# A change to a kernel

A Trainium2 kernel in Tile. Each change is traced through the code before it is run; then its result is given, and at the end why.

## The inputs

From the reference program:

~~~python
D_MODEL = 1024
BATCH = 1
SEQ = 512
DEPTH = 2
N_MEM = 256
XA_HEADS = 4
XA_HD = D_MODEL // XA_HEADS
W_A = D_MODEL
H_A = 8
HD_A = W_A // H_A
CONV_A = 4
C_RG = 8.0
W_B = D_MODEL // 2
POOL_WINDOWS = (2, 4, 8, 16)
G_B = len(POOL_WINDOWS)
HD_B = W_B // G_B
IN_AB = 2 * W_A + W_B
OUT_AB = W_A + W_B
CONV_C = 31
D_FF = 3 * D_MODEL
CONV_F = 3
EPS = 1e-6
N_EVEN = (DEPTH + 1) // 2
N_ODD = DEPTH // 2
kernel_name = "hybrid_rglru_pool_conformer_xattn_convffn"
~~~

The reference program's inputs, by name, type and shape:

~~~text
x: float32 [1, 512, 1024]
mem: float32 [1, 256, 1024]
ab_norm: float32 [1, 1024]
ab_w_in: float32 [1, 1024, 2560]
a_conv_w: float32 [1, 4, 1024]
a_conv_b: float32 [1, 1024]
a_gate_x_w: float32 [1, 8, 128, 128]
a_gate_x_b: float32 [1, 1024]
a_gate_a_w: float32 [1, 8, 128, 128]
a_gate_a_b: float32 [1, 1024]
a_lambda: float32 [1, 1024]
b_group_w: float32 [1, 4, 128, 128]
b_group_b: float32 [1, 512]
b_scale: float32 [1, 512]
ab_w_out: float32 [1, 1536, 1024]
c_norm: float32 [1, 1024]
c_w_pw1: float32 [1, 1024, 2048]
c_b_pw1: float32 [1, 2048]
c_dw_w: float32 [1, 31, 1024]
c_dw_b: float32 [1, 1024]
c_ln_g: float32 [1, 1024]
c_ln_b: float32 [1, 1024]
c_w_pw2: float32 [1, 1024, 1024]
c_b_pw2: float32 [1, 1024]
xa_norm: float32 [2, 1024]
xa_mem_norm: float32 [2, 1024]
xa_wq: float32 [2, 1024, 1024]
xa_wk: float32 [2, 1024, 1024]
xa_wv: float32 [2, 1024, 1024]
xa_wo: float32 [2, 1024, 1024]
f_norm: float32 [2, 1024]
f_w_up: float32 [2, 1024, 6144]
f_dw_w: float32 [2, 3, 3072]
f_dw_b: float32 [2, 3072]
f_w_down: float32 [2, 3072, 1024]
final_norm: float32 [1024]
~~~

## The kernel

This version passes the check below. Parts that the changes do not touch are left out, as marked.

~~~python
# ... lines 1 to 4 stand in the diff
from concourse import mybir
from concourse._compat import with_exitstack
from concourse.masks import make_identity
F32 = mybir.dt.float32
F32R = mybir.dt.float32r
AF = mybir.ActivationFunctionType
ALU = mybir.AluOpType
P = 128
T = 512
H = T // 2
D = 1024
C = D // P
M = 256
HEADS = 4
D_FF = 3 * D
CF = D_FF // P
# ... lines 21 to 29 stand in the diff
N_POOL = [4] * 7 + [0]
LAG = 5
KE = 4
ORDER = (0, 4, 1, 5, 2, 6, 3, 7)
B11, B21, B22, D1, N2, T3, T4 = range(7)
WINDOWS = (2, 4, 8, 16)
_PARAMS = [
    ("xa_mem_norm", 2 * C), ("ab_norm", C), ("a_conv_w", 4 * C), ("a_conv_b", C), ("a_gate_x_b", C), ("a_gate_a_b", C),
    ("a_lambda", C), ("b_group_b", 4), ("b_scale", 4), ("c_norm", C), ("c_b_pw1", 2 * C),
    ("c_dw_w", (TAPS - 4 * min(PE_GROUPS)) * C), ("c_dw_b", C), ("c_ln_g", C), ("c_ln_b", C), ("c_b_pw2", C),
    ("xa_norm", 2 * C), ("f_norm", 2 * C), ("f_dw_w", 6 * CF),
    ("f_dw_b", 2 * CF), ("final_norm", C), ("c_dw_pe", 32 * C),
]
_COL = {}
_n = 0
for _name, _w in _PARAMS:
# ... lines 46 to 75 stand in the diff
        uid[0] += 1
        return f"{s}_{uid[0]}"
    def act_r():
        return act.tile([P, T], F32R, tag="act", name=nm("act"))
    def act_f():
        return act.tile([P, T], F32, tag="act", name=nm("actf"))
    def big_f():
        return Room.pool.tile([P, 2 * T], F32, tag="big", name=nm("big"))
    def big_r():
        return Room.pool.tile([P, 2 * T], F32R, tag="big", name=nm("bigr"))
    def tmp_f(n=T):
        return tmp.tile([P, n], F32, tag="tmp", name=nm("tmp"))
    def main_ps():
        return psum.tile([P, T], F32, tag="mm", name=nm("mm"))
    def aux_ps():
        return aux.tile([P, T], F32, tag="aux", name=nm("aux"))
    wide = [True, 0]
    def mm_ps():
        wide[1] += 1
# ... lines 95 to 131 stand in the diff
            hi = wp.tile([P, D], F32R, tag="whi", name=nm("whi"))
            lo = wp.tile([P, D], F32R, tag="wlo", name=nm("wlo"))
            n = D // parts
            for i in range(0, D, n):
                split(raw[:, i : i + n], hi[:, i : i + n], lo[:, i : i + n], eng)
        return hi, lo
    def split(src, hi=None, lo=None, eng=None):
        hi = act_r() if hi is None else hi
        lo = act_r() if lo is None else lo
        A.activation(hi, src, AF.Copy)
        (eng or V).tensor_tensor(lo, src, hi.bitcast(F32), op=ALU.subtract)
# ... lines 143 to 151 stand in the diff
            hi, lo, i = hi[i // T], lo[i // T], i % T
        return hi[:, i : i + n], lo[:, i : i + n]
    class Norm:
        due = None
        def __init__(self, gain):
            self.gain, self.x, self.ss, self.n = gain, [None] * C, None, 0
        def feed(self, c):
            g = col(self.gain[0], self.gain[1] + c)
            hi, lo = act_r(), act_r()
            A.activation(hi, X[c], AF.Copy, scale=g)
            self.last = V.scalar_tensor_tensor(lo, X[c], g, hi.bitcast(F32), op0=ALU.mult, op1=ALU.subtract)
            self.x[c] = (hi, lo)
            sq = tmp_f()
            A.activation(sq, X[c], AF.Square)
            if self.ss is None:
# ... lines 167 to 174 left out
    class Forms:
        def __init__(self, gain):
            self.gain, self.x, self.ss, self.n, self.raw = gain, [None] * 4, None, 0, [None] * C
        def feed(self, c):
# ... lines 179 to 182 left out
            hi, lo = self.x[j]
# ... lines 184 to 211 left out
        def form(self, f, j):
            hi, lo = self.x[j]
            return hi[:, f], lo[:, f]
    class Scaled:
        def __init__(self, gain):
            self.gain, self.x, self.ss = gain, [None] * C, None
# ... lines 218 to 223 left out
        def scale(self):
            self.r = spread_scale(self.ss, onesf)
        def split(self, c):
            f = act_f()
            V.scalar_tensor_tensor(f, X[c], col(self.gain[0], self.gain[1] + c), self.r, op0=ALU.mult, op1=ALU.mult)
            self.x[c] = split(f)
    def mean_all(s, n=T):
        hi, lo = split(s, act_r()[:, :n], act_r()[:, :n])
        ps = stat_ps()
        PE.matmul(ps[:, :n], ones, hi, start=True, stop=False)
        PE.matmul(ps[:, :n], ones, lo, start=False, stop=True)
        return ps
    def rstd(s, n=T, keep=False):
        return scale_of(mean_all(s, n), n, keep)
    def quarters(ps, xs):
# ... lines 239 to 246 stand in the diff
        A.activation(f, ps, AF.Copy)
        PE.matmul(out, fourth, f, start=True, stop=True)
        return out
    def scale_of(ps, n=T, keep=False):
        sd = tmp_f(n)
        A.activation(sd, ps[:, :n], AF.Sqrt, bias=eps)
        r = small.tile([P, n], F32, tag="rs" if keep else "r", name=nm("r"), bufs=1 if keep else 2)
        V.reciprocal(r, sd)
        return r
    def spread_scale(s, weight):
        ps = stat_ps()
        for j in range(4):
            PE.matmul(ps[:, j : j + 1], s[:, j * P : (j + 1) * P], weight[:, :1], start=True, stop=True)
        rt = small.tile([P, 4], F32, tag="rtok", name=nm("rtok"), bufs=2)
        A.activation(rt, ps[:, :4], AF.Sqrt, bias=eps)
        V.reciprocal(rt, rt)
# ... lines 263 to 268 left out
        PE.matmul(out, unit, d, start=True, stop=True)
        return out
    def project(w, i, xs):
        ps = mm_ps()
        for k in range(C):
            mm3(ps, blk(w, k * P), xs[k], k == 0, k == C - 1)
        if Norm.due:
            Norm.due.r = rstd(Norm.due.ss)
            Norm.due = None
        return ps
    def project_all(ws, xs):
        ps = [mm_ps() for _ in ws]
        for k in range(C):
            for w, p in zip(ws, ps):
                mm3(p, blk(w, k * P), xs[k], k == 0, k == C - 1)
        return ps
    class Memory:
        r = rt = None
        def __init__(self, layer, eng=None, load=True):
            self.layer, self.eng = layer, eng
            self.m = [big_f(), big_f()]
# ... lines 290 to 296 stand in the diff
                at = slice(j * M, (j + 1) * M)
                g = col("xa_mem_norm", self.layer * C + h * 4 + j)
                A.activation(hi[:, at], self.m[h][:, at], AF.Copy, scale=g)
                V.scalar_tensor_tensor(
                    lo[:, at], self.m[h][:, at], g, hi[:, at].bitcast(F32), op0=ALU.mult, op1=ALU.subtract
                )
            self.xs[h] = hi, lo
        def outputs(self):
            self.k = [(big_r(), big_r()) for _ in range(2)]
            self.v = [(big_r(), big_r()) for _ in range(2)]
        def stats(self):
            sq = [self.m[0], self.m[1]]
            for h in range(2):
                A.activation(sq[h], self.m[h], AF.Square)
            s = sq[0]
            V.tensor_tensor(s, s, sq[1], op=ALU.add)
# ... lines 313 to 321 left out
        def chunk(self, c, at=0, n=M):
# ... lines 323 to 335 left out
        def values(self, nh, ready=()):
            ps = [mm_ps(), mm_ps()]
            for kp in range(4):
                w = ready[kp] if kp < len(ready) else self.piece(nh * 4 + kp)
                for i in range(2):
                    k = 2 * kp + i
                    for kc in range(2):
                        mm3(ps[kc], self.chunk(k, kc * P, P), blk(w, i * T, T), k == 0, k == C - 1)
            if Memory.rt is None:
                self.stats()
            for kc in range(2):
                hi, lo = blk(self.v[kc], nh * T, T)
                r = Memory.rt[:, kc : kc + 1]
                A.activation(hi, ps[kc], AF.Copy, scale=r)
                V.scalar_tensor_tensor(lo, ps[kc], r, hi.bitcast(F32), op0=ALU.mult, op1=ALU.subtract)
    def attention(layer, norm, mem, nxt):
        q, o, es, ps, acc = [None] * C, [None] * C, {}, {}, {}
# ... lines 353 to 357 left out
        def scores(h):
            es[h] = []
            for half in range(2):
# ... lines 361 to 374 left out
                for j in range(2):
                    A.activation(
                        e[:, j * M : (j + 1) * M], ps[:, j * M : (j + 1) * M], AF.Exp,
                        bias=mx[:, j : j + 1], scale=1.0 / 16.0, accum_out=sm[:, j : j + 1],
# ... lines 379 to 434 left out
        for n in range(3):
            back(n, range(6, C))
        for n in range(3, C):
# ... lines 438 to 459 stand in the diff
                load(p[:, 1], gate[:, T:])
                load(p[:, 0], value[:, T:])
                load(s1, value[:, :T])
                load(a11, gate[:, :T])
                load(a12, gate[:, T:])
                load(a22, value[:, T:])
                G.dma_start(s3, value[:, :T], accum_op=ALU.add)
# ... lines 467 to 473 stand in the diff
        def up(c):
            w = weights(c)
            x, wps, yps = aux_ps()[:, :H], main_ps()[:, :H], main_ps()[:, :H]
            def product(ps, a, f, first, last):
# ... lines 478 to 484 stand in the diff
            product(x, "a11", B11, True, False)
            copy(s1, x)
            product(wps, "s1", D1, True, False)
# ... lines 488 to 497 left out
            g = tmp.tile([P, T + 4], F32, tag="h", name=nm("h"), bufs=3)[:, 2:]
            G.memset(g[:, :2], 0.0)
            V.tensor_tensor(g[:, 2 + H :], wps, s2, op=ALU.add)
            V.tensor_tensor(g[:, 2 : 2 + H], yps, s1, op=ALU.add)
            V.tensor_tensor(g[:, 2:], g[:, 2:], norm.r, op=ALU.mult)
            y = tmp_f()
            dw = lambda j: col("f_dw_w", (layer * 3 + j) * CF + c)
            A.activation(y, g[:, 2:], AF.Identity, scale=dw(2), bias=col("f_dw_b", layer * CF + c))
            for j in (1, 0):
                V.scalar_tensor_tensor(y, g[:, j : j + T], dw(j), y, op0=ALU.mult, op1=ALU.add)
            A.activation(y, y, AF.Gelu_apprx_tanh)
            G.tensor_tensor(y, y, norm.r, op=ALU.mult)
            G.tensor_tensor(s5, s5, s3, op=ALU.subtract)
            V.scalar_tensor_tensor(y[:, :H], x, -1.0, y[:, :H], op0=ALU.mult, op1=ALU.mult)
# ... lines 512 to 527 stand in the diff
                    for k in range(GC):
                        mm3(ps, blk(w, k * 2 * P + i * P), ys[g * GC + k], k == 0, k == GC - 1)
                    V.tensor_tensor(X[n], X[n], ps, op=ALU.add)
                    if g == NG - 1:
                        nxt.feed(n)
        for g in range(NG):
# ... lines 534 to 538 left out
        if nxt:
            mem = Memory(1)
            mem.operand(0)
            mem.operand(1)
            mem.outputs()
# ... lines 544 to 548 left out
    def finish(y):
        w = [load_w(I["wdown"][(2 * NG - 1) * (C // 2) + j]) for j in range(C // 2)]
        for t, n_t in ((0, 2 * P), (2 * P, 2 * P)):
            blocks = n_t // P
            ss, st, gained = None, stat_ps(), []
            for n in range(C):
# ... lines 555 to 567 left out
                gained.append(g)
            for j in range(blocks):
                for s, first in ((ss, True), (sq, False)):
                    PE.matmul(st[:, j : j + 1], s[:, j * P : (j + 1) * P], onesf[:, :1], start=first, stop=not first)
            r = small.tile([P, 4], F32, tag="rtok", name=nm("rtok"), bufs=2)
            A.activation(r[:, :blocks], st[:, :blocks], AF.Sqrt, bias=eps)
            V.reciprocal(r[:, :blocks], r[:, :blocks])
            for j in range(blocks):
                o = big_f()
                for h in range(2):
                    ps = mm_ps() if j else aux_ps()
                    for c in range(4):
                        PE.transpose(ps[:, c * P : (c + 1) * P], gained[4 * h + c][:, j * P : (j + 1) * P], ident)
                    half = o[:, h * T : (h + 1) * T]
                    if h:
# ... lines 583 to 589 stand in the diff
        def load_in(kind, c):
            at = {"gate": 0, "rec": C, "pool": 2 * C}[kind]
            return load_w(I["win"][at + c])
        def rec(c, xr):
            ps = project(load_in("rec", c), c, norm.x)
            A.activation(xr, ps, AF.Identity, scale=col("a_conv_w", 3 * C + c), bias=col("a_conv_b", c))
            for s in (1, 2, 3):
                V.scalar_tensor_tensor(
                    xr[:, s:], ps[:, : T - s], col("a_conv_w", (3 - s) * C + c), xr[:, s:], op0=ALU.mult, op1=ALU.add
                )
            return split(xr)
        def gates(b, xr, xs):
            if b % 2 == 0:
                gw[b // 2] = load_w(I["wgates"][b // 2])
# ... lines 604 to 611 left out
            for i in range(2):
                at, c = slice(i * T, (i + 1) * T), 2 * b + i
# ... lines 614 to 616 left out
            for i in range(2):
                at = slice(i * T, (i + 1) * T)
# ... lines 619 to 623 left out
            for i in range(2):
                at = slice(i * T, (i + 1) * T)
# ... lines 626 to 635 left out
        def pool(g):
# ... lines 637 to 641 left out
            s, step = z, 1
            while step < w:
                new = tmp_f(T + 16)
                at = 2 * step - 1
                G.tensor_tensor(new[:, at:], s[:, at:], s[:, at - step : T + 16 - step], op=ALU.add)
                s, step = new, 2 * step
# ... lines 648 to 665 left out
        def sm8():
            return small.tile([P, C], F32, tag="sm8", name=nm("sm8"))
        nl, e, s, s2, acc = sm8(), sm8(), sm8(), sm8(), sm8()
        V.tensor_scalar(nl, lam, -1.0, None, op0=ALU.mult)
        V.tensor_tensor(e, lam, nl, op=ALU.max)
        A.activation(e, e, AF.Exp, scale=-1.0)
        V.tensor_scalar(s, e, 2.0, None, op0=ALU.add)
        V.reciprocal(s, s)
        V.tensor_tensor(s, s, e, op=ALU.mult)
        V.tensor_tensor(s2, s, s, op=ALU.mult)
# ... lines 676 to 678 left out
        V.scalar_tensor_tensor(acc, acc, 1.0, s, op0=ALU.add, op1=ALU.mult)
        V.tensor_scalar(nl, nl, 0.0, None, op0=ALU.max)
        lc = small.tile([P, C], F32, tag="lc", name="lc", bufs=1)
        V.scalar_tensor_tensor(lc, acc, 2.0, nl, op0=ALU.mult, op1=ALU.add)
# ... lines 683 to 686 left out
        at = _COL["a_gate_x_b"]
# ... lines 688 to 731 left out
        wide[0] = False
    def conformer(norm, nxt, mem, parked):
        fold = small.tile([P, 32], F32, tag="fold", name="fold", bufs=1)
        V.tensor_reduce(fold, ident.rearrange("p (a b) -> p a b", b=4), axis=mybir.AxisListType.X, op=ALU.add)
        hs, outs = [None] * C, []
        def gate(c, psb):
            b = tmp_f()
            A.activation(b, psb, AF.Sigmoid, bias=col("c_b_pw1", C + c))
            return b
        def pieces(c):
            return load_w(I["pw1"][C + c], V if c == 2 else G), load_w(I["pw1"][c], G)
        def glu(c, w):
            b = gate(c, project(w[0], c, norm.x))
            gated(c, b, project(w[1], c, norm.x))
        def gated(c, b, psa):
            h = tmp.tile([P, T + 4], F32, tag="h", name=nm("h"), bufs=3)
            G.memset(h[:, :4], 0.0)
# ... lines 749 to 758 stand in the diff
        def spread(c):
            n = 4 * PE_GROUPS[c]
            taps[c] = big_f()[:, : n * 32].rearrange("p (a b) -> p a b", b=32)
            first = _COL["c_dw_pe"] + c * 32
            w = par[:, first : first + n]
            G.tensor_tensor(
                taps[c], fold.unsqueeze(1).broadcast_to([P, n, 32]), w.unsqueeze(2).broadcast_to([P, n, 32]), op=ALU.mult
            )
        def conv_pe(c):
            accs[c] = aux_ps()
            def tile(g, j):
                s = 4 * g
                return PE.matmul(
# ... lines 772 to 782 stand in the diff
            first = 4 * PE_GROUPS[c]
            for s in range(first, first + N_POOL[c]):
                if s == first:
                    G.memset(z[:, :s], 0.0)
                    A.activation(z[:, s:], h[:, : T - s], AF.Copy, scale=tap(s, c))
                else:
                    f = tmp_f()
                    A.activation(f[:, s:], h[:, : T - s], AF.Copy, scale=tap(s, c))
                    G.tensor_tensor(z[:, s:], z[:, s:], f[:, s:], op=ALU.add)
            for i, s in enumerate(range(first + N_POOL[c], TAPS)):
                V.scalar_tensor_tensor(ps[:, s:], h[:, : T - s], tap(s, c), ps[:, s:], op0=ALU.mult, op1=ALU.add)
                if i == LAG and pend:
                    merge(*pend.pop())
            if pend:
                merge(*pend.pop())
            pend.append((c, z, ps))
        def merge(c, z, ps):
            if N_POOL[c]:
                V.scalar_tensor_tensor(z, ps, col("c_dw_b", c), z, op0=ALU.add, op1=ALU.add)
            else:
                A.activation(z, ps, AF.Identity, bias=col("c_dw_b", c))
            outs.append(z)
            if c % 4 == 3:
                quarters(mu, outs)
        pend, taps = [], [None] * C
        accs = [None] * C
        w = [load_w(I["pw1"][n]) for n in (C, 0, C + 1, 1)]
# ... lines 810 to 820 stand in the diff
        gated(0, gate(0, ps[0]), ps[1])
        gated(1, gate(1, ps[2]), project(w[3], 1, norm.x))
        mu = stat_ps()
        w = pieces(2)
        for c in range(C):
# ... lines 826 to 831 left out
            elif 1 < c < C - 1:
                glu(c + 1, w)
                if c < C - 2:
                    w = pieces(c + 2)
# ... lines 836 to 842 stand in the diff
                mem.eng = G
# ... lines 844 to 850 stand in the diff
                V.tensor_tensor(outs[c], outs[c], mean, op=ALU.subtract)
                sqs.append(tmp_f())
                A.activation(sqs[c], outs[c], AF.Square)
                if c % 4 == 3:
                    quarters(var, sqs)
            f = tmp_f()
            A.activation(f, var, AF.Copy)
            r = spread_scale(f, fourth)
            xs = []
            for c in range(C):
                V.tensor_tensor(outs[c], outs[c], r, op=ALU.mult)
# ... lines 862 to 868 stand in the diff
            for n in range(KE + 1, C):
                mem.keys(n)
        wide[0] = True
        def finish(n, ps):
            V.scalar_tensor_tensor(X[n], ps, col("c_b_pw2", n), X[n], op0=ALU.add, op1=ALU.add)
            nxt.feed(n)
        w = [load_w(I["pw2"][n]) for n in range(3)]
        for n, ps in enumerate(project_all(w, xs)):
            finish(n, ps)
        for n in range(3, C):
            finish(n, project(load_w(I["pw2"][n], G), n, xs))
        wide[0] = False
# ... lines 881 to 894 stand in the diff
    ready.append(load_w(raw=raw[1]))
    mem.outputs()
    mem.values(0, ready)
    for c in range(C):
        n0.feed(c)
    mem.values(1)
    n0.scale()
    for n in range(C):
        mem.keys(n)
# ... lines 904 to 906 left out
    mixer(n0, n1)
    attention(0, n1, mem, n2)
    mem, parked = ffn(0, n2, n3)
# ... lines 910 to 915 stand in the diff
def _pairs(w, rows):
    k, n = w.shape
    g = k // (rows * P)
    return w.reshape(g, rows, P, n // (2 * P), 2 * P).transpose(0, 3, 2, 1, 4).reshape(g, n // (2 * P), P, rows * 2 * P)
def _layout(inputs):
    a = {k: np.asarray(v) for k, v in inputs.items()}
    params = []
    w = np.concatenate([np.zeros((1, D), np.float32), a["c_dw_w"][0]])[::-1].reshape(8, 4, C, 4, 32)[:, ::-1]
    a["c_dw_w"] = a["c_dw_w"][:, : TAPS - 4 * min(PE_GROUPS)]
    a["c_dw_pe"] = w.transpose(2, 0, 3, 4, 1)
    for name, width in _PARAMS:
        params.append(a[name].reshape(width, P).T)
    wout = a["ab_w_out"][0]
    wout = np.concatenate([wout[: D // 2], wout[D:], wout[D // 2 : D]], axis=0)
    wv = a["xa_wv"].reshape(2, 4, 2, P, 2, T).transpose(0, 4, 1, 3, 2, 5).reshape(2 * C, P, D)
# ... lines 931 to 953 left out
def kernel(**inputs):
# ... lines 955 to 957 left out
    arrays, args = {}, {}
    for name, a in _layout(inputs).items():
        a = np.ascontiguousarray(a)
        arrays[f"in_{name}"] = a
        args[name] = nc.dram_tensor(f"in_{name}", a.shape, mybir.dt.from_np(a.dtype), kind="ExternalInput").ap()
# ... lines 963 to 967 left out
~~~

## The check

Each version is built for the chip and then run in the instruction-level simulator with its race detector on. The run must end, and the outputs must be finite and agree with the reference within bounds. A version can fail by a data race, a semaphore race, a deadlock, NaN or inf, wrong values, a read of memory that it has not written, or a refusal by the build. The simulator fills memory that was never written with NaN and refuses most reads of bytes that still belong to an earlier tile. Tile gives a tile its slot at its first write; tiles of one tag take their slots in the order in which the code first writes them, while other ready work may be reordered; a deadlock over slots is found when the kernel is built.

## Change 1, to the kernel above

~~~diff
--- before.py
+++ after.py
@@ -1,4 +1,6 @@
-from contextlib import ExitStack
+import bisect
+import heapq
+from contextlib import ExitStack, contextmanager
 import numpy as np
 import concourse.bass as bass
 import concourse.tile as tile
@@ -21,9 +23,9 @@
 NG = 6
 GC = CF // NG
 EPS = 1e-6
-AHEAD = 100
-AHEAD_LOAD = 250
-URGENT = 600
+FIFO_TAGS = ("mm", "aux", "stat", "raw", "whi", "wlo", "h")
+DUE_TAGS = ("act",)
+PE_WINDOW = 60
 C_RG = 8.0
 TAPS = 31
 PE_GROUPS = [3] * 7 + [8]
@@ -46,30 +48,407 @@
     _COL[_name] = _n
     _n += _w
 NPAR = _n
+_REGIONS = {}
+class Tiled:
+    def __init__(self, pool, shape, dtype, tag, name, psum, real=None):
+        self.pool, self.shape, self.dtype, self.tag, self.name, self.psum = pool, list(shape), dtype, tag, name, psum
+        self.actual = real
+        self.reads, self.writes, self.nodes = [], [], []
+    def real(self):
+        if self.actual is None:
+            self.actual = self.pool.make(self)
+        return self.actual
+class View:
+    def __init__(self, tile, steps=()):
+        self.tile, self.steps = tile, steps
+    def _step(self, *step):
+        return View(self.tile, self.steps + (step,))
+    def __getitem__(self, at):
+        return self._step("at", at if isinstance(at, tuple) else (at,))
+    def rearrange(self, pattern, **sizes):
+        return self._step("rearrange", pattern, tuple(sorted(sizes.items())))
+    def unsqueeze(self, axis):
+        return self._step("unsqueeze", axis)
+    def broadcast_to(self, shape):
+        return self._step("broadcast_to", tuple(shape))
+    def bitcast(self, dtype):
+        return self._step("bitcast", dtype)
+    def window(self, n):
+        return self._step("window", n)
+    def real(self):
+        ap = self.tile.real()
+        for kind, *a in self.steps:
+            if kind == "at":
+                ap = ap[a[0]]
+            elif kind == "rearrange":
+                ap = ap.rearrange(a[0], **dict(a[1]))
+            elif kind == "window":
+                ap = ap.unsqueeze(1).broadcast_to([ap.shape[0], a[0], ap.shape[1]])
+                dims = [list(d) for d in ap.ap]
+                dims[1][0] = 1
+                ap = bass.AP(ap.tensor, ap.offset, dims)
+            elif kind == "broadcast_to":
+                ap = ap.broadcast_to(list(a[0]))
+            else:
+                ap = getattr(ap, kind)(*a)
+        return ap
+    def region(self):
+        key = (tuple(self.tile.shape), repr(self.steps))
+        if key not in _REGIONS:
+            rows = self.tile.shape[0]
+            rest = self.tile.shape[1:]
+            cols = np.broadcast_to(np.arange(int(np.prod(rest))).reshape(rest), [rows] + list(rest))
+            part = np.broadcast_to(np.arange(rows).reshape([rows] + [1] * len(rest)), cols.shape)
+            extra = 0
+            for kind, *a in self.steps:
+                if kind == "at":
+                    cols, part = cols[a[0]], part[a[0]]
+                elif kind == "rearrange":
+                    sizes = dict(a[1])
+                    if a[0] == "p (a b) -> p a b":
+                        n = cols.shape[1]
+                        s = (sizes["a"], n // sizes["a"]) if "a" in sizes else (n // sizes["b"], sizes["b"])
+                        cols, part = (x.reshape((x.shape[0],) + s) for x in (cols, part))
+                    else:
+                        assert a[0] == "p a b -> p (a b)", a[0]
+                        cols, part = (x.reshape(x.shape[0], -1) for x in (cols, part))
+                elif kind == "unsqueeze":
+                    cols, part = np.expand_dims(cols, a[0]), np.expand_dims(part, a[0])
+                elif kind == "broadcast_to":
+                    cols, part = np.broadcast_to(cols, a[0]), np.broadcast_to(part, a[0])
+                elif kind == "window":
+                    extra = a[0] - 1
+            flags = np.zeros(int(np.prod(rest)) + extra, bool)
+            row = cols[0].ravel()
+            for e in range(extra + 1):
+                flags[row + e] = True
+            mask = int.from_bytes(np.packbits(flags, bitorder="little").tobytes(), "little")
+            _REGIONS[key] = int(part.min()), int(part.max()), mask, cols.shape
+        return _REGIONS[key]
+    @property
+    def shape(self):
+        return list(self.region()[3])
+class Pool:
+    def __init__(self, rec, name, bufs, psum=False, open_pool=None, real=None):
+        self.rec, self.name, self.bufs, self.psum, self.actual, self.open_pool = rec, name, bufs, psum, real, open_pool
+        self.caps = {}
+    def tile(self, shape, dtype, tag, name, bufs=None):
+        self.caps.setdefault(tag, bufs or self.bufs)
+        return View(Tiled(self, shape, dtype, tag, name, self.psum))
+    def make(self, t):
+        if self.actual is None:
+            self.actual = self.open_pool()
+        return self.actual.tile(t.shape, t.dtype, tag=t.tag, name=t.name, bufs=self.caps[t.tag])
+class Node:
+    def __init__(self, index, eng):
+        self.index, self.eng, self.calls, self.us, self.tail = index, eng, [], 0.0, 0.0
+        self.table = None
+        self.before, self.after = set(), set()
+        self.start = self.end = None
+class Engine:
+    def __init__(self, rec, name, actual):
+        self.rec, self.name, self.actual = rec, name, actual
+    def __getattr__(self, method):
+        return lambda *args, **how: self.rec.call(self, method, args, how)
+class Recorder:
+    HOP = 0.15
+    WIRE = 0.85 / (256 * 1024)
+    LAND = 2.0
+    def __init__(self, tc):
+        self.tc, self.nc = tc, tc.nc
+        self.nodes, self.tiles, self.open = [], [], None
+        nc = tc.nc
+        self.V, self.A, self.G, self.PE, self.SP = (
+            Engine(self, n, a)
+            for n, a in (("DVE", nc.vector), ("ACT", nc.scalar), ("POOL", nc.gpsimd), ("PE", nc.tensor), ("SP", nc.sync))
+        )
+    @contextmanager
+    def atomic(self):
+        assert self.open is None
+        self.open = False
+        yield
+        self.open = None
+    def call(self, eng, method, args, how):
+        if self.open:
+            node = self.open
+            assert node.eng == eng.name
+        else:
+            node = Node(len(self.nodes), eng.name)
+            self.nodes.append(node)
+            if self.open is False:
+                self.open = node
+        writes = [args[0]] + ([how["accum_out"]] if "accum_out" in how else [])
+        reads = [a for a in list(args[1:]) + [v for k, v in how.items() if k != "accum_out"] if isinstance(a, View)]
+        for v in reads:
+            self.touch(node, v, False)
+        for v in writes:
+            if isinstance(v, View):
+                self.touch(node, v, True)
+        node.calls.append((eng.actual, method, args, how))
+        self.cost(node, eng.name, method, args, how, reads)
+        return node
+    def touch(self, node, v, write):
+        t = v.tile
+        lo, hi, mask, _ = v.region()
+        if t.psum:
+            lo, hi, mask = 0, 127, 1
+        if not t.nodes:
+            self.tiles.append(t)
+        if not t.nodes or t.nodes[-1] is not node:
+            t.nodes.append(node)
+        def meets(e):
+            return e[0] <= hi and lo <= e[1] and e[2] & mask
+        for e in t.writes + (t.reads if write else []):
+            if meets(e) and e[3] is not node:
+                node.before.add(e[3])
+        if write:
+            keep = lambda e: not (lo <= e[0] and e[1] <= hi and (e[2] & mask) == e[2])
+            t.writes = [e for e in t.writes if keep(e)]
+            t.reads = [e for e in t.reads if keep(e)]
+            t.writes.append((lo, hi, mask, node))
+        else:
+            t.reads.append((lo, hi, mask, node))
+    def cost(self, node, eng, method, args, how, reads):
+        out = args[0]
+        n = int(np.prod((reads[0] if not isinstance(out, View) else out).shape[1:]))
+        if method == "dma_start":
+            src = out if isinstance(out, View) else reads[0]
+            node.tail += self.WIRE * 4 * n * src.shape[0]
+            node.us += {"SP": 0.06, "ACT": 0.06, "POOL": 1.1}[eng]
+        elif eng == "PE":
+            if method == "transpose":
+                node.us += 0.115
+            elif out.shape[0] == 32:
+                node.us += 0.43 / 4
+            else:
+                plain = args[1].tile.dtype == F32
+                node.us += max(0.11, 0.0135 + n / 2400.0) * (4 if plain and n > 128 else 1)
+        elif eng == "ACT":
+            wide = max([n] + [int(np.prod(r.shape[1:])) for r in reads[:1]])
+            node.us += 0.2 + wide * 0.00083
+            if isinstance(how.get("scale"), View) or isinstance(how.get("bias"), View):
+                node.us += 0.08 + 0.08 * isinstance(how.get("bias"), View)
+            if "accum_out" in how:
+                node.us += 0.2
+            f = args[2]
+            if f not in (AF.Copy, AF.Identity, AF.Square):
+                node.table = f
+        elif eng == "DVE":
+            wide = max([n] + [int(np.prod(r.shape[1:])) for r in reads[:1]])
+            if method == "reciprocal":
+                node.us += 0.15 + wide * 0.00625
+            elif method == "tensor_tensor_scan":
+                node.us += 0.2 + wide * 0.0025
+            elif method in ("memset", "tensor_scalar"):
+                node.us += 0.07 + wide * 0.00105
+            else:
+                node.us += 0.18 + wide * 0.00107
+        else:
+            node.us += 0.08 + n * (0.00236 if method != "memset" else 0.001)
+    def plan(self):
+        nodes = self.nodes
+        for o in nodes:
+            for b in o.before:
+                b.after.add(o)
+        ideal = 0.0
+        for o in nodes:
+            o.ideal = None
+            if o.eng == "PE":
+                o.ideal = ideal
+                ideal += o.us
+        end = ideal
+        for t in self.tiles:
+            t.first = t.nodes[0]
+        for o in nodes:
+            o.makes = []
+        for t in self.tiles:
+            t.first.makes.append(t)
+        def late(extra):
+            for o in reversed(nodes):
+                due = end if o.ideal is None else o.ideal + o.us
+                for a in list(o.after) + extra.get(o, []):
+                    due = min(due, a.due - self.HOP - (o.tail + self.LAND if o.tail else 0.0))
+                o.due = due - 1.15 * o.us
+        def turn(t):
+            return (t.first.due if t.tag in DUE_TAGS else 0.0, t.first.index)
+        late({})
+        tags = {}
+        for t in self.tiles:
+            tags.setdefault((id(t.pool), t.tag), []).append(t)
+        extra = {}
+        for (_, tag), ts in tags.items():
+            ts.sort(key=lambda t: turn(t))
+            if tag in FIFO_TAGS:
+                cap = ts[0].pool.caps[tag]
+                for t, u in zip(ts, ts[cap:]):
+                    for o in t.nodes:
+                        if o.index < u.first.index:
+                            extra.setdefault(o, []).append(u.first)
+        late(extra)
+        queue = {}
+        for k, ts in tags.items():
+            ts.sort(key=lambda t: turn(t))
+            for i, t in enumerate(ts):
+                t.ticket, t.key = i, k
+            queue[k] = [list(range(len(ts))), ts[0].pool.caps[ts[0].tag]]
+        rooms = []
+        for t in self.tiles:
+            if t.pool.open_pool and t.pool not in rooms:
+                rooms.append(t.pool)
+        rooms.sort(key=lambda p: p.name)
+        left_in = {p: sum(1 for t in self.tiles if t.pool is p) for p in rooms}
+        wait = {o: len(o.before) for o in nodes}
+        users = {t: len(t.nodes) for t in self.tiles}
+        ready = {e: [] for e in ("PE", "ACT", "DVE", "POOL", "SP")}
+        free = dict.fromkeys(ready, 0.0)
+        events = [0.0]
+        soon = []
+        done = 0
+        wire, table, now = 0.0, None, 0.0
+        count = 0
+        def rank(o):
+            return o.index if o.eng == "PE" else o.due
+        opens = {}
+        for t in self.tiles:
+            for o in t.nodes[1:]:
+                if t.first not in o.before:
+                    opens.setdefault(t.first, []).append(o)
+                    wait[o] += 1
+        for o in nodes:
+            if not wait[o]:
+                heapq.heappush(soon, (0.0, o.index, "ready", o))
+        pe_next = [o for o in nodes if o.eng == "PE"]
+        head = 0
+        while done < len(nodes):
+            while soon and soon[0][0] <= now + 1e-9:
+                _, _, what, o = heapq.heappop(soon)
+                if what == "ready":
+                    bisect.insort(ready[o.eng], (rank(o), o.index, o))
+                elif what == "end":
+                    for t in set(o.touched):
+                        users[t] -= 1
+                        if not users[t]:
+                            queue[t.key][1] += 1
+                            if t.pool in left_in:
+                                left_in[t.pool] -= 1
+            for e, r in ready.items():
+                if free[e] > now + 1e-9:
+                    continue
+                while head < len(pe_next) and pe_next[head].start is not None:
+                    head += 1
+                for i, (_, _, o) in enumerate(r):
+                    if e == "PE" and head < len(pe_next) and o.index > pe_next[min(head + PE_WINDOW, len(pe_next) - 1)].index:
+                        break
+                    need = {}
+                    ok = True
+                    for t in o.makes:
+                        q = queue[t.key]
+                        need[t.key] = need.get(t.key, 0) + 1
+                        if q[1] < need[t.key] + bisect.bisect_left(q[0], t.ticket):
+                            ok = False
+                            break
+                        if t.pool in left_in and any(left_in[p] for p in rooms[: rooms.index(t.pool)]):
+                            ok = False
+                            break
+                    if not ok:
+                        continue
+                    us = o.us
+                    if o.table is not None and o.table != table:
+                        us += 1.28
+                        table = o.table
+                    o.start = now
+                    free[e] = now + us
+                    o.end = now + us
+                    if o.tail:
+                        wire = max(wire, o.end) + o.tail
+                        o.end = wire + self.LAND
+                    for t in o.makes:
+                        queue[t.key][0].remove(t.ticket)
+                        queue[t.key][1] -= 1
+                    del r[i]
+                    done += 1
+                    heapq.heappush(soon, (o.end, o.index, "end", o))
+                    hop = lambda a: o.end + (0.0 if a.eng == o.eng and not o.tail else self.HOP)
+                    for a, at in [(a, hop(a)) for a in o.after] + [(a, now) for a in opens.get(o, [])]:
+                        wait[a] -= 1
+                        a.at = max(getattr(a, "at", 0.0), at)
+                        if not wait[a]:
+                            heapq.heappush(soon, (a.at, a.index, "ready", a))
+                    break
+            later = [f for f in free.values() if f > now + 1e-9]
+            if soon:
+                later.append(max(soon[0][0], now + 1e-6))
+            if done < len(nodes):
+                if not later:
+                    raise RuntimeError(
+                        f"the plan stands still at {now:.1f} with {len(nodes) - done} left: "
+                        + "; ".join(
+                            f"{e} {[(o.calls[0][1], str(getattr(o.calls[0][2][0], 'tile', None) and o.calls[0][2][0].tile.name), [(t.tag, t.ticket, queue[t.key][0][:2], queue[t.key][1]) for t in o.makes]) for _, _, o in r[:3]]}"
+                            for e, r in ready.items() if r
+                        )
+                    )
+                now = min(later)
+        self.span = max(o.end for o in nodes)
+        return sorted(nodes, key=lambda o: (o.start, o.index))
+    def run(self):
+        for o in self.nodes:
+            o.touched = []
+        for t in self.tiles:
+            for o in t.nodes:
+                o.touched.append(t)
+        traced = self.nc.cur_bb.bb.instructions
+        last, taken = {}, {}
+        real = lambda a: a.real() if isinstance(a, View) else a
+        def follow(i, j):
+            self.tc.add_manual_dep(
+                i, j.name,
+                mybir.DependencyInfo(mybir.DependencyClass.NoSync, mybir.DependencyReason.DATA), reason="plan",
+            )
+        for o in self.plan():
+            n = len(traced)
+            for eng, method, args, how in o.calls:
+                getattr(eng, method)(*[real(a) for a in args], **{k: real(v) for k, v in how.items()})
+            for i in traced[n:]:
+                if i.engine in last:
+                    follow(i, last[i.engine])
+                last[i.engine] = i
+            for t in o.makes:
+                if t.key in taken and taken[t.key].engine != traced[n].engine:
+                    follow(traced[n], taken[t.key])
+                taken[t.key] = traced[n]
 @with_exitstack
 def trunk(ctx: ExitStack, tc: tile.TileContext, I: dict, out: bass.AP):
     nc = tc.nc
-    V, A, G, PE = nc.vector, nc.scalar, nc.gpsimd, nc.tensor
-    cpool = ctx.enter_context(tc.tile_pool(name="const", bufs=1))
-    xpool = ctx.enter_context(tc.tile_pool(name="x", bufs=1))
-    act = ctx.enter_context(tc.tile_pool(name="act", bufs=32))
-    wp = ctx.enter_context(tc.tile_pool(name="w", bufs=4))
-    tmp = ctx.enter_context(tc.tile_pool(name="tmp", bufs=8))
-    small = ctx.enter_context(tc.tile_pool(name="small", bufs=8))
-    psum = ctx.enter_context(tc.tile_pool(name="ps", bufs=5, space=bass.MemoryType.PSUM))
-    stat = ctx.enter_context(tc.tile_pool(name="stat", bufs=1, space=bass.MemoryType.PSUM))
-    aux = ctx.enter_context(tc.tile_pool(name="aux", bufs=2, space=bass.MemoryType.PSUM))
+    rec = Recorder(tc)
+    V, A, G, PE, SP = rec.V, rec.A, rec.G, rec.PE, rec.SP
+    cpool = Pool(rec, "const", 1, real=ctx.enter_context(tc.tile_pool(name="const", bufs=1)))
+    xpool = Pool(rec, "x", 1, real=ctx.enter_context(tc.tile_pool(name="x", bufs=1)))
+    act = Pool(rec, "act", 32, real=ctx.enter_context(tc.tile_pool(name="act", bufs=32)))
+    wp = Pool(rec, "w", 4, real=ctx.enter_context(tc.tile_pool(name="w", bufs=4)))
+    tmp = Pool(rec, "tmp", 8, real=ctx.enter_context(tc.tile_pool(name="tmp", bufs=8)))
+    small = Pool(rec, "small", 8, real=ctx.enter_context(tc.tile_pool(name="small", bufs=8)))
+    psum = Pool(
+        rec, "ps", 5, True, real=ctx.enter_context(tc.tile_pool(name="ps", bufs=5, space=bass.MemoryType.PSUM))
+    )
+    stat = Pool(
+        rec, "stat", 1, True, real=ctx.enter_context(tc.tile_pool(name="stat", bufs=1, space=bass.MemoryType.PSUM))
+    )
+    aux = Pool(
+        rec, "aux", 2, True, real=ctx.enter_context(tc.tile_pool(name="aux", bufs=2, space=bass.MemoryType.PSUM))
+    )
     class Room:
         stack = None
         pool = None
         count = 0
     def room(kind, bufs):
-        if Room.stack is not None:
-            Room.stack.close()
-        Room.stack = ExitStack()
         Room.count += 1
-        Room.pool = Room.stack.enter_context(tc.tile_pool(name=f"{kind}{Room.count}", bufs=bufs))
-    ctx.callback(lambda: Room.stack.close())
+        name = f"{kind}{Room.count}"
+        def open_pool():
+            if Room.stack is not None:
+                Room.stack.close()
+            Room.stack = ExitStack()
+            return Room.stack.enter_context(tc.tile_pool(name=name, bufs=bufs))
+        Room.pool = Pool(rec, f"{Room.count}{kind}", bufs, open_pool=open_pool)
     room("big", 15)
     uid = [0]
     def nm(s):
@@ -95,37 +474,38 @@
         return aux_ps() if wide[0] and wide[1] % 7 in (2, 5) else main_ps()
     def stat_ps():
         return stat.tile([P, T], F32, tag="stat", name=nm("stat"))
-    eps = cpool.tile([P, 1], F32, tag="eps", name="eps")
-    G.memset(eps, EPS)
+    def const(tag, shape, dtype, fill=None):
+        v = cpool.tile(shape, dtype, tag=tag, name=tag, bufs=1)
+        if fill is not None:
+            nc.gpsimd.memset(v.tile.real(), fill)
+        return v
+    eps = const("eps", [P, 1], F32, EPS)
     A.activation(small.tile([P, 1], F32, tag="warm", name="warm", bufs=1), eps, AF.Copy)
-    par = cpool.tile([P, NPAR], F32, tag="par", name="par")
+    par = const("par", [P, NPAR], F32)
     A.dma_start(par[:, : 3 * C], I["params"][:, : 3 * C])
     xall = xpool.tile([P, C, T], F32, tag="x", name="x")
     X = [xall[:, c] for c in range(C)]
     def col(name, i=0):
         j = _COL[name] + i
         return par[:, j : j + 1]
-    onesf = cpool.tile([P, P], F32, tag="onesf", name="onesf")
-    G.memset(onesf, 1.0 / D)
-    fourth = cpool.tile([P, P], F32, tag="fourth", name="fourth")
-    G.memset(fourth, 1.0 / 32)
-    unit = cpool.tile([P, P], F32, tag="unit", name="unit")
-    G.memset(unit, 1.0)
-    ones = cpool.tile([P, P], F32R, tag="ones", name="ones")
+    onesf = const("onesf", [P, P], F32, 1.0 / D)
+    fourth = const("fourth", [P, P], F32, 1.0 / 32)
+    unit = const("unit", [P, P], F32, 1.0)
+    ones = const("ones", [P, P], F32R)
     V.tensor_copy(ones, onesf)
     idle = stat_ps()
     for _ in range(14):
         PE.matmul(idle[:, :P], onesf, onesf, start=True, stop=True)
-    ident = cpool.tile([P, P], F32, tag="ident", name="ident")
-    make_identity(nc, ident)
-    invt = cpool.tile([P, 16], F32, tag="invt", name="invt")
+    ident = const("ident", [P, P], F32)
+    make_identity(nc, ident.tile.real())
+    invt = const("invt", [P, 16], F32)
     for t in range(16):
-        G.memset(invt[:, t : t + 1], 1.0 / (t + 1))
-    def load_w(src=None, eng=None, raw=None, parts=1, ahead=AHEAD, park=False):
-        with tc.high_priority(0 if raw is not None else ahead):
+        nc.gpsimd.memset(invt.tile.real()[:, t : t + 1], 1.0 / (t + 1))
+    def load_w(src=None, eng=None, raw=None, parts=1, park=False):
+        if True:
             if raw is None:
                 raw = wp.tile([P, D], F32, tag="raw", name=nm("raw"), bufs=3)
-                nc.sync.dma_start(raw, src)
+                SP.dma_start(raw, src)
             if park:
                 both = [split(raw[:, i : i + T], None, None, eng) for i in (0, T)]
                 return [b[0] for b in both], [b[1] for b in both]
@@ -143,9 +523,10 @@
         return hi, lo
     def mm3(ps, w, x, first, last, chain=False):
         (wh, wl), (xh, xl) = w, x
-        PE.matmul(ps, wh, xh, start=first, stop=False, skip_group_check=chain)
-        PE.matmul(ps, wh, xl, start=False, stop=False, skip_group_check=chain)
-        PE.matmul(ps, wl, xh, start=False, stop=last, skip_group_check=chain)
+        with rec.atomic():
+            PE.matmul(ps, wh, xh, start=first, stop=False, skip_group_check=chain)
+            PE.matmul(ps, wh, xl, start=False, stop=False, skip_group_check=chain)
+            PE.matmul(ps, wl, xh, start=False, stop=last, skip_group_check=chain)
     def blk(w, i, n=P):
         hi, lo = w
         if isinstance(hi, list):
@@ -239,8 +620,8 @@
         def quarter(j):
             n = len(xs) - 4 + j
             return PE.matmul(ps[32 * j : 32 * j + 32], onesf[:, :32], xs[n], start=n < 4, stop=n >= 4)
-        with tc.issue_after(quarter(3).ins):
-            for j in range(3):
+        with rec.atomic():
+            for j in range(4):
                 quarter(j)
     def total(ps, out):
         f = tmp_f()
@@ -290,7 +671,7 @@
             self.xs = [None, None]
             if load:
                 for h in range(2):
-                    nc.sync.dma_start(self.m[h], I["mem"][h])
+                    SP.dma_start(self.m[h], I["mem"][h])
         def operand(self, h):
             hi, lo = big_r(), big_r()
             for j in range(4):
@@ -438,22 +819,17 @@
             back(n, range(C))
     def ffn(layer, norm, nxt):
         ys = {}
-        chain, spare = [], []
+        spare = []
         def half(src):
             if not spare:
                 hi = wp.tile([P, D], F32R, tag="whi", name=nm("whi"))
                 lo = wp.tile([P, D], F32R, tag="wlo", name=nm("wlo"))
                 spare.extend([(hi[:, T:], lo[:, T:]), (hi[:, :T], lo[:, :T])])
             return split(src, *spare.pop())
-        def load(out, src):
-            if chain:
-                with tc.issue_after(chain.pop().ins):
-                    chain.append(nc.sync.dma_start(out, src))
-            else:
-                chain.append(nc.sync.dma_start(out, src))
+        load = SP.dma_start
         def weights(c):
             gate, value = (I["wup"][(layer * 2 + i) * CF + c] for i in range(2))
-            with tc.high_priority(AHEAD_LOAD):
+            if True:
                 p = wp.tile([P, 2, T], F32, tag="raw", name=nm("raw"), bufs=3)
                 s3, s1, a11, a12, a22 = [act_f() for _ in range(5)]
                 load(s3, gate[:, :T])
@@ -467,7 +843,7 @@
                 G.dma_start(p[:, 1], value[:, T:], accum_op=ALU.add)
                 G.dma_start(s1, value[:, T:], accum_op=ALU.add)
                 G.dma_start(p, s3.unsqueeze(1).broadcast_to([P, 2, T]), accum_op=ALU.add)
-            with tc.high_priority(AHEAD):
+            if True:
                 s2, s4 = p[:, 0], p[:, 1]
                 return dict((n, half(b)) for n, b in zip(
                     ("a11", "s1", "s2", "s4", "s3", "a12", "a22"), (a11, s1, s2, s4, s3, a12, a22)))
@@ -478,7 +854,7 @@
                 for j in range(4):
                     mm3(ps, blk(w[a], j * P), norm.form(f, j), first and j == 0, last and j == 3, True)
             def copy(out, ps, scale=1.0):
-                with tc.high_priority(URGENT):
+                if True:
                     A.activation(out, ps, AF.Copy, scale=scale)
             s, t = tmp_f(), tmp_f()
             s1, s2, s3, s5 = s[:, :H], s[:, H:], t[:, :H], t[:, H:]
@@ -512,16 +888,16 @@
             V.tensor_tensor(y[:, H:], s5, y[:, H:], op=ALU.mult)
             ys[c] = split(y)
         def down_weights(g, j):
-            with tc.high_priority(AHEAD_LOAD):
+            if True:
                 halves = [act_f(), act_f()]
                 for i in range(2):
                     load(halves[i], I["wdown"][(layer * NG + g) * (C // 2) + j][:, i * T : (i + 1) * T])
-            with tc.high_priority(AHEAD):
+            if True:
                 w = [half(h) for h in halves]
                 return [h for h, l in w], [l for h, l in w]
         def down(g, js=range(C // 2)):
             for j in js:
-                w = load_w(I["wdown"][(layer * NG + g) * (C // 2) + j]) if g == NG - 1 else down_weights(g, j)
+                w = down_weights(g, j)
                 for i in range(2):
                     n = 2 * j + i
                     ps = mm_ps()
@@ -583,7 +959,7 @@
                         A.activation(half, ps, AF.Copy, scale=r[:, j : j + 1])
                     else:
                         V.tensor_scalar(half, ps, r[:, j : j + 1], None, op0=ALU.mult)
-                    (A if h else nc.sync).dma_start(out[t // P + j][:, h * T : (h + 1) * T], half)
+                    (A if h else SP).dma_start(out[t // P + j][:, h * T : (h + 1) * T], half)
     def mixer(norm, nxt):
         gw = {}
         h_of, y = [None] * C, [None] * (C + 4)
@@ -749,10 +1125,7 @@
             V.scalar_tensor_tensor(h[:, 4:], psa, col("c_b_pw1", c), b, op0=ALU.add, op1=ALU.mult)
             stacked = [act_f() for _ in range(4)]
             for j in range(4):
-                v = h[32 * j : 32 * j + 32, 1 : 1 + T].unsqueeze(1).broadcast_to([32, 4, T])
-                dims = [list(d) for d in v.ap]
-                dims[1][0] = 1
-                nc.sync.dma_start(stacked[j], bass.AP(v.tensor, v.offset, dims))
+                SP.dma_start(stacked[j], h[32 * j : 32 * j + 32, 1 : 1 + T].window(4))
             hs[c] = h[:, 4:], stacked
         def tap(s, c):
             return col("c_dw_w", (TAPS - 1 - s) * C + c)
@@ -772,11 +1145,10 @@
                     accs[c][32 * j : 32 * j + 32, s:], taps[c][:, 4 * g + j], hs[c][1][j][:, : T - s],
                     start=s == 0, stop=g == PE_GROUPS[c] - 1,
                 )
-            with tc.issue_after(tile(0, 3).ins):
-                for g in range(PE_GROUPS[c]):
-                    for j in range(3 if g == 0 else 4):
-                        last = tile(g, j)
-            return last
+            for g in range(PE_GROUPS[c]):
+                with rec.atomic():
+                    for j in range(4):
+                        tile(g, j)
         def conv(c):
             h, ps = hs[c][0], accs[c]
             z = act_f()
@@ -810,11 +1182,11 @@
         for n in range(KE):
             mem.keys(n, parked[n])
             if n == 1:
-                with tc.high_priority(URGENT):
+                if True:
                     norm.scale()
         spread(0)
         spread(1)
-        with tc.high_priority(URGENT):
+        if True:
             for c in range(C):
                 norm.split(c)
         ps = project_all(w[:3], norm.x)
@@ -836,7 +1208,7 @@
             gate2 = b
             if c == C - 1:
                 mem.keys(KE)
-            last = conv_pe(c)
+            conv_pe(c)
             if c < C - 2:
                 spread(c + 2)
             elif c == C - 1:
@@ -844,7 +1216,7 @@
                 ready = [mem.piece(i, park=True) for i in range(4)] + [mem.piece(i) for i in range(4, 8)]
             conv(c)
         merge(*pend.pop())
-        with tc.high_priority(URGENT):
+        if True:
             mean = total(mu, aux_ps())
             var, sqs = aux_ps(), []
             for c in range(C):
@@ -862,7 +1234,7 @@
                 f = act_f()
                 A.activation(f, outs[c], AF.Silu, scale=col("c_ln_g", c), bias=col("c_ln_b", c))
                 xs.append(split(f))
-        with tc.issue_after(last.ins):
+        if True:
             mem.values(0, ready[:4])
             mem.values(1, ready[4:])
             mem.eng = None
@@ -881,14 +1253,14 @@
     n0 = Scaled(("ab_norm", 0))
     mem = Memory(0, load=False)
     raw = [wp.tile([P, D], F32, tag="raw", name=nm("raw"), bufs=3) for _ in range(2)]
-    nc.sync.dma_start(mem.m[0][:, :T], I["mem"][0][:, :T])
-    nc.sync.dma_start(raw[0], I["wv"][0])
-    nc.sync.dma_start(mem.m[0][:, T:], I["mem"][0][:, T:])
-    nc.sync.dma_start(mem.m[1], I["mem"][1])
-    nc.sync.dma_start(raw[1], I["wv"][1])
-    nc.sync.dma_start(par[:, 3 * C :], I["params"][:, 3 * C :])
+    SP.dma_start(mem.m[0][:, :T], I["mem"][0][:, :T])
+    SP.dma_start(raw[0], I["wv"][0])
+    SP.dma_start(mem.m[0][:, T:], I["mem"][0][:, T:])
+    SP.dma_start(mem.m[1], I["mem"][1])
+    SP.dma_start(raw[1], I["wv"][1])
+    SP.dma_start(par[:, 3 * C :], I["params"][:, 3 * C :])
     for c in range(C):
-        nc.sync.dma_start(X[c], I["x"][c])
+        SP.dma_start(X[c], I["x"][c])
     mem.operand(0)
     ready = [load_w(raw=raw[0])]
     mem.operand(1)
@@ -910,6 +1282,8 @@
     conformer(n3, n4, mem, parked)
     attention(1, n4, mem, n5)
     ffn(1, n5, None)
+    rec.run()
+    Room.stack.close()
 def _cols(w):
     k, n = w.shape
     return w.reshape(k // P, P, n // P, P).transpose(2, 1, 0, 3).reshape(n // P, P, k)
~~~

### Trace

1. Hunks in order.
   - Imports gain `bisect`, `heapq`, `contextmanager`. `AHEAD`, `AHEAD_LOAD`, `URGENT` go; `FIFO_TAGS`, `DUE_TAGS`, `PE_WINDOW` come.
   - `Tiled`, `View`, `Pool`, `Node`, `Engine`, `Recorder` are new: calls are recorded, planned, then replayed.
   - Pools are wrapped with the same bufs (act 32, w 4, tmp 8, PSUM 5+1+2). Rooms open lazily.
   - `const` makes constants; some are filled at once through `nc.gpsimd`.
   - `load_w` loses `ahead`; `mm3`, `quarters` and `conv_pe` become atomic nodes; the `nc.sync` calls shown become `SP`.
   - `ffn` loses the load chain, and `down` always uses `down_weights`.
   - The stacked DMA uses `.window(4)`. The printed `issue_after` and `high_priority` blocks go.
   - `rec.run()` and `Room.stack.close()` end the trunk.

2. Constants. `const("eps", ..., EPS)` calls `v.tile.real()`, so the tile exists and its memset is traced before the replay. `onesf`, `fourth`, `unit`, `ident` and `invt` do the same. `ones` and `par` have no fill; their first recorded nodes are `V.tensor_copy(ones, onesf)` and `A.dma_start(par[:, : 3 * C], ...)`, which make them at replay. Does any read come before these bytes exist? The filled ones are written in the trace before every recorded instruction, and Tile tracks that RAW itself. The second part of `par` is written by `SP.dma_start(par[:, 3 * C :], ...)`, and `touch` ties readers to the meeting columns. Closed.

3. Dependencies. `touch` takes `args[0]` and `accum_out` as writes and other views as reads. An in-place `A.activation(y, y, ...)` is recorded as a read, then a write, with `e[3] is not node` excluding itself. On a write, older entries wholly covered are dropped only after the loop over `t.writes + t.reads` added them to `before`. A later node therefore reaches them through the new writer. Accumulating DMAs such as `G.dma_start(s3, value[:, :T], accum_op=ALU.add)` write `args[0]`, so they follow the load of `s3`. Then `G.dma_start(p, s3..., accum_op=ALU.add)` reads `s3` and writes `p`, after both. Closed.

4. Regions. For `h[32*j : 32*j+32, 1:1+T].window(4)`, `extra` is 3, so flags cover columns 1 to T+3 of a T+4 row, with partitions 32j to 32j+31. That is what the overlapping pattern reads. The real form repeats the old `dims[1][0] = 1`. For `ident.rearrange("p (a b) -> p a b", b=4)`, the shape becomes 128×32×4, and the other printed `rearrange` with that pattern takes `b=32`. A pattern on a left-out line other than this one and `p a b -> p (a b)` would stop at the assert; none is printed.

5. PSUM groups. Plan order may reorder PE nodes within a 60-node window. Can one `start=True` fall inside another group of its bank? `touch` sets `lo, hi, mask = 0, 127, 1` for PSUM, so every access to one PSUM tile meets every other one and the recorded order in that bank stays, apart from reads among themselves. In `quarters` the order becomes j = 0,1,2,3 instead of 3 first. Each j writes its own quadrant, and the Trainium skill's PSUM page says groups in different quadrants of a bank are independent. In `conv_pe` s=0 starts all four quadrants before s=4 adds; for c=7 the loop runs g=0..7. All have full K, so no different row tiles meet. Closed.

6. Replay order. `sorted(nodes, key=(o.start, o.index))`: is it a legal serial program? A dependent becomes ready at `o.end` or later, and `us` is always positive, so it starts strictly later. A non-dependent user of a tile waits through `opens` for the tile's first node; at equal times its larger index sorts it after. First writes therefore come first. Closed.

7. Slots. A node starts only when `q[1] >= need + bisect_left(q[0], ticket)`. For `act`, 32 slots exist: ticket 0 needs one free, ticket 31 with all others outstanding needs 32, and an overtaking tile leaves one for each earlier ticket. Slots return at "end", when `users[t]` reaches 0; `touched` is a per-node list, walked through `set`, and `users` counts distinct nodes, since nodes are recorded contiguously. So at each start in serial order, live tiles plus the new one fit the cap.

8. Does Tile's own allocation then close a cycle? `follow(i, last[i.engine])` fixes each engine's order, and `taken` fixes first-write order across engines for a tag. Take the earliest instruction in the trace not yet issued: its predecessors are earlier, and the tiles allocated from its tag are only the earlier ones. Those that the plan had released have all their users earlier. It can issue. No slot deadlock follows, if `plan` itself finishes.

9. Can `plan` stand still? It would raise `the plan stands still`. FIFO tickets follow program order, for which the old allocation worked. `act` tickets follow `due`, and `late` makes `due` smaller along every dependency by at least HOP plus 1.15·us, so a producer's first write outranks its consumer's. A mixture of tags could still hold slots while waiting on another tag; no printed trip shows such a cycle. The exact count needs the left-out lines, so this stays a risk and not a finding.

10. Rooms. Keys are `f"{Room.count}{kind}"`, and `left_in` keeps a later room's first tile until every tile of earlier rooms has ended. At replay `open_pool` closes the old stack when that first tile is made, so no later instruction names the old room. The last stack closes after `rec.run()`. Closed.

11. `down` with `g == NG - 1`. `down_weights` returns lists of two halves, and `blk` picks `hi[i // T]`: k=0,i=0 gives 0; k=1,i=1 gives 384; k=3,i=1 gives 896, in half 1 at 384. All widths are 128, so none crosses 512. The halves count: `weights` takes 7 for each of 24, 168; six groups of four take 2 each, 48. The total 216 is even, so `spare` leaves nothing hanging in layer 0. `finish` in layer 1 still calls `load_w` with both whole tiles. Closed.

12. Manual edges. By default `split` writes `hi` on ACT and `lo` on DVE, both tag `act`. If `lo` is the next `act` tile, `follow` puts a NoSync edge between two instructions that also have a true RAW edge. Could this hide the wait? The stated meaning is an added scheduling edge, while Tile's access history draws the data edge. Nothing printed replaces one with the other, but nothing printed shows how the two merge.

13. Names. `load_w` no longer takes `ahead`; the printed callers pass `eng`, `raw`, `park` or nothing. `self.last` now holds a `Node` without `.ins`; the printed lines do not read it. `last = conv_pe(c)` and `issue_after(last.ins)` go together. Any reader on left-out lines cannot be judged.

14. Numerics: the same instructions with the same operands, except the last group's weights, which are split in halves by the same `split`. DVE and ACT operands are unchanged, so legality is too.

15. Weighing. No certain fault appears. The remaining risks are a standstill in `plan`, the merging of NoSync with data edges, and unseen uses of old names. The riskiest new access is an early first write to a reused `act` slot; `if q[1] < need[t.key] + bisect.bisect_left(q[0], t.ticket)` and the replay chain close it. A pass is expected.

Verdict before the run: it passes the check (chance of passing: 70 in 100).

### Result

The version passed the check.

## Why change 1 passed

A near version deadlocked:

~~~text
DeadlockException: Deadlock detected!
Tile raw_701_167 (needed by I-168, InstDMACopy from kernel.py::399) is waiting for a slot of tag 'raw' of pool 'w' (bufs=3); all of that tag's slots are held by raw_629_160, raw_657_162, raw_678_165.
If the tiles on a line above must be live at the same time, raise bufs= for their tag or give some of them another tag.
  line 1326, in kernel: with tile.TileContext(nc) as tc:
~~~

From that version to this one:

~~~diff
--- before.py
+++ after.py
@@ -309,8 +309,13 @@
         def rank(o):
             return o.index if o.eng == "PE" else o.due
+        opens = {}
+        for t in self.tiles:
+            for o in t.nodes[1:]:
+                if t.first not in o.before:
+                    opens.setdefault(t.first, []).append(o)
+                    wait[o] += 1
         for o in nodes:
             if not wait[o]:
                 heapq.heappush(soon, (0.0, o.index, "ready", o))
-        finished = []
         pe_next = [o for o in nodes if o.eng == "PE"]
         head = 0
@@ -364,7 +369,8 @@
                     done += 1
                     heapq.heappush(soon, (o.end, o.index, "end", o))
-                    for a in o.after:
+                    hop = lambda a: o.end + (0.0 if a.eng == o.eng and not o.tail else self.HOP)
+                    for a, at in [(a, hop(a)) for a in o.after] + [(a, now) for a in opens.get(o, [])]:
                         wait[a] -= 1
-                        a.at = max(getattr(a, "at", 0.0), o.end + (0.0 if a.eng == o.eng and not o.tail else self.HOP))
+                        a.at = max(getattr(a, "at", 0.0), at)
                         if not wait[a]:
                             heapq.heappush(soon, (a.at, a.index, "ready", a))
@@ -392,6 +398,11 @@
                 o.touched.append(t)
         traced = self.nc.cur_bb.bb.instructions
-        last = {}
+        last, taken = {}, {}
         real = lambda a: a.real() if isinstance(a, View) else a
+        def follow(i, j):
+            self.tc.add_manual_dep(
+                i, j.name,
+                mybir.DependencyInfo(mybir.DependencyClass.NoSync, mybir.DependencyReason.DATA), reason="plan",
+            )
         for o in self.plan():
             n = len(traced)
@@ -400,9 +411,10 @@
             for i in traced[n:]:
                 if i.engine in last:
-                    self.tc.add_manual_dep(
-                        i, last[i.engine].name,
-                        mybir.DependencyInfo(mybir.DependencyClass.NoSync, mybir.DependencyReason.DATA), reason="plan",
-                    )
+                    follow(i, last[i.engine])
                 last[i.engine] = i
+            for t in o.makes:
+                if t.key in taken and taken[t.key].engine != traced[n].engine:
+                    follow(traced[n], taken[t.key])
+                taken[t.key] = traced[n]
 @with_exitstack
 def trunk(ctx: ExitStack, tc: tile.TileContext, I: dict, out: bass.AP):
~~~

The weak point is that the kernel plans slots itself, while Tile gives a slot at the first write it schedules. The pass needs both orders to agree. The rule comes from the code and the builder's message.

Two additions tie them. `if t.first not in o.before:` with `wait[o] += 1` holds every other user of a tile until its planned first node starts. Without it, `load(p[:, 0], value[:, T:])`, disjoint from `load(p[:, 1], gate[:, T:])`, could be planned first and take a `raw` slot that `o.makes` never charged to it. Halves of one `whi` tile are exposed likewise. `follow(traced[n], taken[t.key])` orders successive first writes of a tag on different engines, which the per-engine chain through `last` leaves free.

The near version lacks both. Its message has `raw_701_167` waiting while `raw_629_160`, `raw_657_162` and `raw_678_165` hold all three slots. Every printed first write of `raw` is on SP, so the cross-engine edge does not act between them. The message does not name which addition sufficed; neither was tried alone (not run).

On a chip. No chip run of this version is shown, and a pass in the simulator leaves that open.

The trace in hindsight. The forecast was right. Steps 6, 7 and 8 decided it: first nodes precede other users, the plan respects the caps, and the replay chain carries that order into Tile. One detail of step 13 is false, since no printed call of `load_w` passes `park`: the printed `park=True` goes to `mem.piece`. Step 8 names only the two kinds of edge; its claim about slots also needs the `opens` rule of step 6. The recounts hold: 24 × 7 = 168, 6 × 4 × 2 = 48, 216 in all, and 896 falls in half 1 at 384. The result settles, for this build, the doubts of step 9 on a standstill, step 12 on merged edges, and steps 4 and 13 on unseen lines. Step 9 rested partly on those lines and on the earlier allocation having worked.

To carry over. When a kernel plans its own order over Tile's slots, check that each tile's charged node is the first to touch it in the replay, and that first writes of one tag on different engines are ordered as planned.
